# A change to a kernel

A Trainium2 kernel in raw Bass. Each change is traced through the code before it is run; then its result is given, and at the end why.

## The inputs

From the reference program:

~~~python
D_MODEL = 1024
BATCH = 1
SEQ = 1024
DEPTH = 1
N_META = 16
EPS = 1e-6
MLA_HEADS = 8
MLA_NOPE = 64
MLA_ROPE = 32
MLA_V = 64
Q_LORA = 384
KV_LORA = 256
ROPE_BASE = 10000.0
Q_BLOCK = 128
MLA_WIDTH = MLA_HEADS * MLA_V
HG_HEADS = 4
HG_DK = 128
HG_DV = 128
HG_CHUNK = 64
HG_FWIDTH = HG_HEADS * HG_DK
HG_WIDTH = HG_HEADS * HG_DV
N_GROUPS = 8
EXPERTS_PER_GROUP = 8
N_EXPERTS = N_GROUPS * EXPERTS_PER_GROUP
TOP_K = 2
D_EXPERT = 256
MOE_BLOCK = 128
IN_SIZES = (Q_LORA, KV_LORA, MLA_ROPE, HG_FWIDTH, HG_FWIDTH, HG_WIDTH, HG_WIDTH, D_MODEL, D_MODEL)
D_IN = sum(IN_SIZES)
kernel_name = 'hybrid_mla_hgrn2_hiermoe_block'
_drawn_inputs = setup_inputs
def setup_inputs(seed: int = 0) -> dict:
    key = jax.random.key(seed)
    ks = jax.random.split(key, 24)
    f32 = jnp.float32
    def nrm(k, shape, scale):
        return jax.random.normal(k, shape, f32) * scale
    def gain(k, shape):
        return 1.0 + 0.02 * jax.random.normal(k, shape, f32)
    return {
        'x': nrm(ks[0], (BATCH, SEQ, D_MODEL), 1.0),
        'meta_tokens': nrm(ks[1], (N_META, D_MODEL), 1.0),
        'attn_norm': gain(ks[2], (DEPTH, D_MODEL)),
        'w_in': nrm(ks[3], (DEPTH, D_MODEL, D_IN), D_MODEL ** -0.5),
        'q_norm': gain(ks[4], (DEPTH, Q_LORA)),
        'w_uq': nrm(ks[5], (DEPTH, Q_LORA, MLA_HEADS * (MLA_NOPE + MLA_ROPE)), Q_LORA ** -0.5),
        'kv_norm': gain(ks[6], (DEPTH, KV_LORA)),
        'w_ukv': nrm(ks[7], (DEPTH, KV_LORA, MLA_HEADS * (MLA_NOPE + MLA_V)), KV_LORA ** -0.5),
        'lb_table': nrm(ks[8], (DEPTH + 1, HG_FWIDTH), 0.5),
        'hg_norm': gain(ks[9], (DEPTH, HG_WIDTH)),
        'w_br_mla': nrm(ks[10], (DEPTH, MLA_WIDTH, D_MODEL), MLA_WIDTH ** -0.5),
        'w_br_hgrn': nrm(ks[11], (DEPTH, HG_WIDTH, D_MODEL), HG_WIDTH ** -0.5),
        'b_gate': nrm(ks[12], (DEPTH, 2, D_MODEL), 0.02),
        'w_out': nrm(ks[13], (DEPTH, D_MODEL, D_MODEL), D_MODEL ** -0.5),
        'ffn_norm': gain(ks[14], (DEPTH, D_MODEL)),
        'w_group': nrm(ks[15], (DEPTH, D_MODEL, N_GROUPS), D_MODEL ** -0.5),
        'b_group': nrm(ks[16], (DEPTH, N_GROUPS), 0.01),
        'w_route': nrm(ks[17], (DEPTH, D_MODEL, N_EXPERTS), D_MODEL ** -0.5),
        'b_route': nrm(ks[18], (DEPTH, N_EXPERTS), 0.01),
        'w1': nrm(ks[19], (DEPTH, N_EXPERTS, D_MODEL, D_EXPERT), D_MODEL ** -0.5),
        'w3': nrm(ks[20], (DEPTH, N_EXPERTS, D_MODEL, D_EXPERT), D_MODEL ** -0.5),
        'w2': nrm(ks[21], (DEPTH, N_EXPERTS, D_EXPERT, D_MODEL), D_EXPERT ** -0.5),
        'final_norm': gain(ks[22], (D_MODEL,)),
    }
def setup_inputs(seed=0):
    import zlib
    import numpy as np
    out = dict(_drawn_inputs(seed))
    spreads = {}
    factors = {'attn_norm': 3.287,
     'q_norm': 8.0,
     'kv_norm': 8.0,
     'hg_norm': 15.547,
     'b_gate': 6.649,
     'b_group': 36.88,
     'b_route': 39.944,
     'final_norm': 7.975,
     'ffn_norm': 8.0,
     'w_group': 2.729,
     'w_route': 2.915,
     'w1': 2.715}
    for name, (base, spread) in spreads.items():
        noise = np.random.default_rng([zlib.crc32(name.encode()), seed]).standard_normal(out[name].shape)
        drawn = base * np.exp(spread * noise) if base else spread * noise
        out[name] = __import__('jax').numpy.asarray(drawn.astype(out[name].dtype))
    for name, factor in factors.items():
        out[name] = (out[name] * factor).astype(out[name].dtype)
    return out
~~~

## The kernel

This version passes the check below. Parts that the changes do not touch are left out, as marked.

~~~python
from contextlib import ExitStack
import numpy as np
import concourse.bass as bass
from concourse import mybir
F32 = mybir.dt.float32
F32R = mybir.dt.float32r
I32 = mybir.dt.int32
U32 = mybir.dt.uint32
ACT = mybir.ActivationFunctionType
ALU = mybir.AluOpType
AX = mybir.AxisListType
P = 128
D = 1024
DK = D // P
SEQ = 1024
TT = SEQ // P
META = 16
# ... lines 18 to 20 left out
NOPE, VD, HEADS = 64, 64, 8
QH = NOPE + ROPE
# ... lines 23 to 32 left out
GROUPS, PER_GROUP, EXPERTS, DE = 8, 8, 64, 256
ROWS = 4
SLOTS = 1024
CAP = 64
NBUF = 7
XB = 3
PAIRS = EXPERTS // 2
# ... lines 40 to 46 left out
        self.eng, self.sem, self.base, self.k = eng, sem, 0, 0
# ... lines 48 to 69 left out
        self.w1, self.w3, self.w2 = a["w1"], a["w3"], a["w2"]
# ... lines 71 to 78 left out
    def sem(name):
        made.append(nc.alloc_semaphore(name=name))
        return made[-1]
# ... lines 82 to 87 left out
def mm3(pe, out, lh, ll, rh, rl, start, stop):
    pe.matmul(out, lh, rh, start=start, stop=False)
    pe.matmul(out, lh, rl, start=False, stop=False)
    return pe.matmul(out, ll, rh, start=False, stop=stop)
def phase_project(nc, g):
    NCH = SEQ // CH
    NB = 2 * DK
    with ExitStack() as ph:
        sb = lambda n, s, d=F32: ph.enter_context(nc.sbuf_tensor(n, s, d))
        sem = semaphores(nc, ph)
# ... lines 98 to 121 left out
        right = lambda n, sh: g.qkv.enter_context(nc.sbuf_tensor(n, sh, F32, side="right"))
        g.QT, g.KT = right("QT", [QH, HEADS, SEQ]), right("KT", [QH, HEADS, NT])
        g.V = right("V", [P, HEADS, TT + 1, VD])
        on = vt[:, 0:SEQ]
# ... lines 126 to 136 left out
        sum_ok, root_ok, u_ok, u_tr, uh_ok, ul_ok = (sem("h_sum_ok"), sem("h_root_ok"), sem("h_u_ok"), sem("h_u_tr"),
# ... lines 138 to 164 left out
        bank = lambda i, a=0, n=512, rows=P: g.ps[0:rows, i * 512 + a:i * 512 + a + n]
# ... lines 166 to 169 left out
        RB, TB, AB, OB, ZB = 3, 4, 5, 6, 7
# ... lines 171 to 184 left out
        ORDER = [0, TT, 1, 2, 3, 4, 5, 6, 7]
# ... lines 186 to 201 left out
        def _(sp):
# ... lines 203 to 208 left out
            def load_w(J):
# ... lines 210 to 215 left out
                elif kind in "VK":
                    part = kv_src[:, :, :, NOPE:P] if kind == "V" else kv_src[:, :, :, 0:NOPE]
# ... lines 218 to 220 left out
                else:
                    part = q_src[:, :, :, NOPE:QH] if kind == "R" else q_src[:, :, 4 * r:4 * r + 4, 0:NOPE]
# ... lines 223 to 454 left out
        def _(dve):
# ... lines 456 to 541 left out
            def squares_n(z):
# ... lines 543 to 545 left out
                for j in NORM_TILES[z]:
                    dve.wait_ge(raw_ok, sum(len(cols_of(LAT + m)) for m in range(j + 1)))
                    one = raw[j][:, 0:width]
# ... lines 549 to 557 left out
            def normed_n(z):
# ... lines 559 to 561 left out
                for j in NORM_TILES[z]:
                    one = raw[j][:, 0:width]
# ... lines 564 to 679 left out
        def _(pe):
            def flip(n):
# ... lines 682 to 685 left out
                for j in range(DK):
                    last = pe.transpose(turned_u(n, rows)[:, j, :], u[n % 2][0:rows, j::DK], g.ident[0:rows, 0:rows])
# ... lines 688 to 714 left out
            def half(J, n, y):
# ... lines 716 to 724 left out
                for j in range(4 * y, 4 * y + 4):
                    last = mm3(pe, bank(p % 3, 0, m, rows), wh[J % 2][:, j, 0:rows], wl[J % 2][:, j, 0:rows], g.uTh[:, j, col:col + m],
# ... lines 727 to 729 left out
            def head_piece(J, n):
# ... lines 731 to 735 left out
                if kind == "V":
                    rows = P if n < TT else META
                    for j in range(2):
                        last = mm3(pe, bank(p % 3, 0, 512, rows), ckh[:, j, n * P:n * P + rows], ckl[:, j, n * P:n * P + rows],
                                   hi[:, j * 512:(j + 1) * 512], lo[:, j * 512:(j + 1) * 512], j == 0, j == 1)
                elif kind == "K":
                    for j in range(2):
                        cols = slice(j * 512 + n // 3 * P, j * 512 + n // 3 * P + P)
                        last = mm3(pe, bank(p % 3, 0, m), hi[:, cols], lo[:, cols], ckh[:, j, c:c + m], ckl[:, j, c:c + m],
                                   j == 0, j == 1)
                else:
                    for j in range(3):
                        cols = slice(j * 256 + n // 2 * P, j * 256 + n // 2 * P + P)
                        last = mm3(pe, bank(p % 3, 0, m), hi[:, cols], lo[:, cols], cqh[:, j, c:c + m], cql[:, j, c:c + m],
# ... lines 750 to 792 left out
            def turn_values(r):
# ... lines 794 to 796 left out
                for y in range(2):
                    for t in range(4):
                        tt = 4 * y + t
                        last = pe.transpose(bank((RB, ZB)[y], t * P, P), vt[:, META + tt * P:META + (tt + 1) * P], g.ident[:, :])
                    last.then_inc(vtr, 1)
                pe.transpose(bank(AB, 0, P, META), vt[:, 0:META], g.ident[:, :]).then_inc(vtr, 1)
            def turn_results(r, y):
# ... lines 804 to 808 left out
                for t in range(4):
                    last = pe.transpose(bank(RB, t * P, P), ot[:, 4 * y + t, :], g.ident[:, :])
# ... lines 811 to 863 left out
def phase_attention(nc, g):
    with ExitStack() as ph:
        sb = lambda n, s, d=F32: ph.enter_context(nc.sbuf_tensor(n, s, d))
        sem = semaphores(nc, ph)
# ... lines 868 to 883 left out
        PAIRS, REST = HEADS // 2, 2
        S_BANK, T_BANK, O_BANK, R_BANK, RO_BANK, F_BANK = (0, 2), 4, 6, 0, 3, 7
# ... lines 886 to 888 left out
        rows = lambda i: P - META if i == 0 else P
# ... lines 890 to 897 left out
        turned = lambda k, n, m: g.ps[:, (T_BANK + k) * 512:(T_BANK + k) * 512 + n * P].rearrange(
# ... lines 899 to 1001 left out
        def _(dve):
# ... lines 1003 to 1026 left out
            def gated(p):
# ... lines 1028 to 1031 left out
                one = g.br_gate[f % 2][:, 1, q * 512:(q + 1) * 512]
# ... lines 1033 to 1083 left out
        def _(pe):
# ... lines 1085 to 1125 left out
            def fill(h):
# ... lines 1127 to 1132 left out
                for j in (2 * y, 2 * y + 1):
                    last = mm3(pe, fill_bank, g.br_wh[f % 2][:, j, :], g.br_wl[f % 2][:, j, :], g.ohTh[:, j, cols],
# ... lines 1135 to 1183 left out
def expert_loaders(g):
    up = [a[0].rearrange("e (p j) f -> p e j f", j=DK) for a in (g.w1, g.w3)]
    down = g.w2[0].rearrange("e (j p) n -> p e j n", j=2)
    def load_up(eng, e, b):
        for r in range(2):
            eng.dma_start(g.r13[b][:, r, :, :], up[r][:, bass.ds(e, 1), :, :].rearrange("p a j f -> p (a j) f")
                          ).then_inc(g.w_up_in[b], 16)
    def load_down(eng, e, b):
        eng.dma_start(g.r2[b][:, :, :], down[:, bass.ds(e, 1), :, :].rearrange("p a j n -> p (a j) n")
                      ).then_inc(g.w_down_in[b], 16)
    return load_up, load_down
def merge_part(nc, g, sem):
    w, wh, wl, wo, M = g.br_w, g.br_wh, g.br_wl, g.wo_raw, g.M
    wo_in = [sem(f"e_wo_in{b}") for b in range(2)]
    woh_ok, wol_ok = sem("e_woh_ok"), sem("e_wol_ok")
    w_in = [sem(f"e_w_in{b}") for b in range(2)]
    gate_in = [sem(f"e_gate_in{n}") for n in range(DK)]
    wh_ok, wl_ok, mm_ok, g_ok, m_ok = sem("e_wh_ok"), sem("e_wl_ok"), sem("e_mm_ok"), sem("e_g_ok"), sem("e_m_ok")
    g.m_ok, g.wol_ok, g.mm_ok = m_ok, wol_ok, mm_ok
# ... lines 1203 to 1208 stand in the diff
    ORDER = [(n, q) for n in range(DK - 2) for q in range(2)] + [(n, q) for q in range(2) for n in (DK - 2, DK - 1)]
    done = lambda n, q: ORDER.index((n, q)) + 1
    def sync(sp):
# ... lines 1212 to 1215 left out
        def load_gates(n):
            if n >= 4:
                sp.wait_ge(m_ok, done(n - 4, 1) if n < 6 else done(n - 6, 1))
            sp.dma_start(gate[n], g.gates[n * P:(n + 1) * P, :]).then_inc(gate_in[n], 16)
            for q in range(2):
                sp.dma_start(M[q][:, n, :], g.gates[D + n * P:D + (n + 1) * P, q * 512:(q + 1) * 512]).then_inc(gate_in[n], 16)
        def load_out(n):
            if n >= 2:
                sp.wait_ge(wol_ok, n - 1)
            sp.dma_start(wo[n % 2][:, :, :], wo_src[:, 2 * n:2 * n + 2, :]).then_inc(wo_in[n % 2], 16)
# ... lines 1226 to 1241 left out
    def scalar(act):
        def high(n):
            if n >= 2:
                act.wait_ge(mm_ok, done(n - 2, 1))
                act.wait_ge(w_in[n % 2], 16 * ((n - 2) // 2) + 16)
# ... lines 1247 to 1253 stand in the diff
            if n < 6:
                high_out(n - 2)
    def tensor(pe):
        for n, q in ORDER:
            if n:
                pe.wait_ge(wl_ok, n)
            if n >= 4:
                pe.wait_ge(m_ok, done(n - 4, q))
            cols = slice(q * 512, (q + 1) * 512)
            for j in range(4):
                last = mm3(pe, bank(2 * (n % 4) + q), wh[n % 2][:, j, :], wl[n % 2][:, j, :], g.omTh[:, j, cols],
                           g.omTl[:, j, cols], j == 0, j == 3)
            last.then_inc(mm_ok, 1)
    def merge_piece(dve, n, q):
        cols = slice(q * 512, (q + 1) * 512)
        one = gate[n][:, cols]
        if n >= 2:
            dve.wait_ge(gate_in[n], 48)
        dve.wait_ge(mm_ok, done(n, q))
        dve.tensor_tensor(one, one, bank(2 * (n % 4) + q), ALU.mult).then_inc(g_ok, 1)
        dve.wait_ge(g_ok, done(n, q))
        dve.tensor_tensor(M[q][:, n, :], one, other[n][:, cols] if n < 2 else M[q][:, n, :], ALU.add).then_inc(m_ok, 1)
    def merge_low(dve, n):
        dve.wait_ge(wh_ok, n)
# ... lines 1278 to 1284 stand in the diff
def output_part(nc, g, sem):
    with ExitStack() as here:
        mh, ml, x = g.mh, g.ml, g.h_tile
        merged = lambda t: g.M[t // 4][:, :, t % 4 * P:t % 4 * P + P]
        sb = lambda n, s, d=F32: here.enter_context(nc.sbuf_tensor(n, s, d))
        gain, hT = g.norm_gain, g.hT
        u, junk = sb("f_u", [P, D]), sb("f_junk", [P, 512])
        R = GROUPS + EXPERTS
# ... lines 1293 to 1297 left out
        V = [sb(f"f_V{b}", [P, 2, 3, EXPERTS]) for b in range(2)]
# ... lines 1299 to 1303 left out
        xr, xr_in = g.xrow, g.x_in
        cst_in, cst, z_ok, rec_z = sem("f_cst_in"), sem("f_cst"), sem("f_z_ok"), sem("f_rec_z")
        x_in = [sem(f"f_x_in{b}") for b in range(2)]
        h_out = g.h_out = [sem(f"f_h_out{b}") for b in range(2)]
        u_out = sem("f_u_out")
        mh_ok, ml_ok, wr_ok, w_mm, h_ok, ss_ok, s0_ok, rt_ok, u_ok = (
            sem("f_mh_ok"), sem("f_ml_ok"), sem("f_wr_ok"), sem("f_w_mm"), sem("f_h_ok"), sem("f_ss_ok"), sem("f_s0_ok"),
            sem("f_rt_ok"), sem("f_u_ok"))
        h_tr, hT_ok, lg_mm, lg_ok, eg_ok, d_ok, ed_ok, M_ok, ga_ok, Vt_ok, Vg_ok = (
            sem("f_h_tr"), sem("f_hT_ok"), sem("f_lg_mm"), sem("f_lg_ok"), sem("f_eg_ok"), sem("f_d_ok"), sem("f_ed_ok"),
            sem("f_M_ok"), sem("f_ga_ok"), sem("f_Vt_ok"), sem("f_Vg_ok"))
        rk_mm, P_ok, oh_mm, cum_ok, slot_ok, rows_ok, warm_ok, dv, rec_out = (
            sem("f_rk_mm"), sem("f_P_ok"), sem("f_oh_mm"), sem("f_cum_ok"), sem("f_slot_ok"), sem("f_rows_ok"),
            sem("f_warm_ok"), sem("f_dv"), sem("f_rec_out"))
        g.rec_out, g.most_ok = rec_out, sem("f_most_ok")
        bank = lambda i, a=0, n=512: g.ps[:, i * 512 + a:i * 512 + a + n]
        LG = lambda t: bank(6 if t < TT - 1 else 0, 0, R)
        RK, LISTS = bank(6, P, EXPERTS), lambda a, n: bank(7, a, n)
        def sync(sp):
            def load_x(t):
                sp.dma_start(x[t % 2][:, :], g.x[0, t * P:(t + 1) * P, :]).then_inc(x_in[t % 2], 16)
            def store_h(t):
                sp.wait_ge(h_ok, 2 * t + 2)
                sp.dma_start(g.h[t * P:(t + 1) * P, :], x[t % 2][:, :]).then_inc(h_out[t % 2], 16)
            def store_u(t):
                sp.wait_ge(u_ok, t + 1)
# ... lines 1330 to 1334 left out
            sp.dma_start(br[:, 0:GROUPS], g.b_group[0:1, :].to_broadcast([P, GROUPS])).then_inc(cst_in, 16)
            sp.dma_start(br[:, GROUPS:R], g.b_route[0:1, :].to_broadcast([P, EXPERTS])).then_inc(cst_in, 16)
            sp.dma_start(gain[:, :], g.ffn_norm[0:1, :].to_broadcast([P, D])).then_inc(cst_in, 16)
# ... lines 1338 to 1341 left out
            sp.wait_ge(g.m_ok, 2 * DK)
            g.load_up(sp, 0, 0)
# ... lines 1344 to 1349 stand in the diff
                    sp.wait_ge(h_tr, 2 * t + 2)
                    sp.wait_ge(h_out[t % 2], 16 * (t // 2 + 1))
                    load_x(t + 2)
                if t == 0:
                    g.load_down(sp, 1, 1)
                    g.load_down(sp, 2, 2)
                elif t == 1:
                    sp.wait_ge(ml_ok, 4)
                    g.load_up(sp, 2, 2)
# ... lines 1359 to 1373 stand in the diff
            pool.iota(io128[:, :, :], pattern=[[0, 2], [1, EXPERTS]], base=0, channel_multiplier=0,
                      allow_small_or_imprecise_dtypes=True).then_inc(cst, 1)
# ... lines 1376 to 1378 left out
            pool.affine_select(out=upper[:, :], in_=g.ones[:, :], compare_op=ALU.is_gt, fill=0.0, base=0,
# ... lines 1380 to 1388 left out
            pool.memset(xr[0], 0.0).then_inc(z_ok, 1)
            def record(t):
# ... lines 1391 to 1393 left out
                for c in range(2):
                    pool.indirect_dma_start(out=g.table, out_offset=bass.IndirectOffsetOnAxis(ap=g.slot[:, t, c:c + 1], axis=0),
# ... lines 1396 to 1404 stand in the diff
            for i in range(XB - 1):
                pool.indirect_dma_start(out=xr[i], out_offset=None, in_=g.u2,
# ... lines 1407 to 1409 left out
        def scalar(act):
            def split(t):
# ... lines 1412 to 1414 left out
                if t >= 2:
                    act.wait_ge(w_mm, 2 * (t - 2) + 2)
                act.activation(mh[t % 2][:, :, :], merged(t), ACT.Copy).then_inc(mh_ok, 1)
# ... lines 1418 to 1427 left out
            def turned(t, q):
                act.wait_ge(h_tr, 2 * t + q + 1)
                if t:
                    act.wait_ge(lg_mm, t)
                act.activation(hT[:, 4 * q:4 * q + 4, :], bank(4 + q).rearrange("p (j t) -> p j t", j=4), ACT.Copy).then_inc(hT_ok, 1)
            def table(t, func, n):
                if 2 * t + n:
                    act.wait_ge(warm_ok, 2 * t + n)
                act.activation(warm[:, :], g.eps[:, :], func).then_inc(warm_ok, 1)
# ... lines 1437 to 1441 left out
            def valued(t):
                one = V[t % 2]
# ... lines 1444 to 1446 left out
                for k in range(2):
                    act.activation(one[:, k, 0, :], one[:, k, 2, :], ACT.Copy, scale=tok[:, t:t + 1]).then_inc(Vt_ok, 1)
                act.wait_ge(ga_ok, t + 1)
                for k in range(2):
                    act.activation(one[:, k, 1, :], one[:, k, 2, :], ACT.Copy, scale=g.rec[:, t, k, 1:2]).then_inc(Vg_ok, 1)
            split(0)
            split(1)
            table(0, ACT.Sqrt, 0)
            for t in range(TT):
                square(t, 0)
                if t == TT - 1:
                    turned(t, 0)
                square(t, 1)
# ... lines 1460 to 1472 stand in the diff
                dve.wait_ge(mh_ok, t + 1)
                dve.tensor_tensor(ml[t % 2][:, :, :], merged(t), mh[t % 2][:, :, :].bitcast(F32), ALU.subtract).then_inc(ml_ok, 1)
            def add(t, q):
                if q == 0:
                    dve.wait_ge(x_in[t % 2], 16 * (t // 2) + 16)
                dve.wait_ge(w_mm, 2 * t + q + 1)
                cols = slice(q * 512, (q + 1) * 512)
                dve.tensor_tensor(x[t % 2][:, cols], x[t % 2][:, cols], bank(2 * (t % 2) + q), ALU.add).then_inc(h_ok, 1)
            def first_sum(t):
# ... lines 1482 to 1484 left out
                dve.tensor_scalar(st[:, 2:3], st[:, 0:1], 1.0 / D, EPS, ALU.mult, ALU.add).then_inc(s0_ok, 1)
            def scaled(t):
# ... lines 1487 to 1490 left out
                dve.scalar_tensor_tensor(out=u[:, :], in0=x[t % 2][:, :], scalar=sc[:, 14:15], in1=gain[:, :],
                                         op0=ALU.mult, op1=ALU.mult).then_inc(u_ok, 1)
            def choose(t):
                M = V[t % 2]
# ... lines 1495 to 1527 left out
            def place(t):
                M = V[t % 2]
# ... lines 1530 to 1560 left out
            for t in range(TT):
                add(t, 0)
                if t < TT - 1:
                    first_sum(t)
# ... lines 1565 to 1570 stand in the diff
                scaled(t)
                if t + 2 < TT:
# ... lines 1573 to 1578 left out
            halves = [(k, slice(k * CAP, (k + 1) * CAP)) for k in range(2)]
            for k, part in halves:
                dve.tensor_scalar(g.src[part, :], LISTS(0, EXPERTS)[part, k::2], SKIP, None, ALU.add).then_inc(rows_ok, 1)
            for k, part in halves:
                c.mark(dve.tensor_scalar(srcf[part, :], LISTS(0, EXPERTS)[part, k::2], SKIP, None, ALU.add))
            dve.tensor_copy(g.gate[:, :], LISTS(EXPERTS, EXPERTS)).then_inc(rows_ok, 1)
            dve.wait_ge(dv, c.now())
            for k, part in halves:
                dve.scalar_tensor_tensor(out=g.dst[part, :], in0=srcf[part, :], scalar=2.0,
                                         in1=LISTS(2 * EXPERTS, EXPERTS)[part, k::2], op0=ALU.mult, op1=ALU.add).then_inc(rows_ok, 1)
# ... lines 1589 to 1591 left out
        def tensor(pe):
            def quarter(t, n):
# ... lines 1594 to 1596 left out
                        pe.wait_ge(g.wol_ok, DK // 2)
                    pe.wait_ge(ml_ok, t + 1)
# ... lines 1599 to 1606 stand in the diff
                pe.wait_ge(h_ok, 2 * t + q + 1)
                if t:
                    pe.wait_ge(hT_ok, 2 * (t - 1) + q + 1)
                for j in range(4):
                    last = pe.transpose(bank(4 + q, j * P, P), x[t % 2][:, (4 * q + j) * P:(4 * q + j + 1) * P], g.ident[:, :])
                last.then_inc(h_tr, 1)
            def logits(t, q):
                pe.wait_ge(hT_ok, 2 * t + q + 1)
                if q == 0:
                    if t:
                        pe.wait_ge(lg_ok, t)
                    else:
                        pe.wait_ge(wr_ok, DK)
                for j in range(4 * q, 4 * q + 4):
                    last = pe.matmul(LG(t), hT[:, j, :], wr[:, j, :], start=j == 0, stop=j == DK - 1)
                if q:
                    last.then_inc(lg_mm, 1)
            def ranks(t):
# ... lines 1625 to 1628 left out
                pe.matmul(RK, g.ones[:, :], Mcum[:, :], start=False, stop=True).then_inc(rk_mm, 1)
# ... lines 1630 to 1661 left out
            pe.matmul(RK, g.ones[:, :], Mcum[:, :], start=True, stop=True).then_inc(rk_mm, 1)
    return sync, gpsimd, scalar, vector, tensor
def experts_part(nc, g, sem):
    HALF = DE // 2
    LATE = (SLOTS // CAP - 1) * EXPERTS
    with ExitStack() as here:
        sb = lambda n, s, d=F32: here.enter_context(nc.sbuf_tensor(n, s, d))
        x, x_in = g.xrow, g.x_in
        xT = [sb(f"m_xT{b}", [P, DK, P]) for b in range(2)]
        sig = [sb(f"m_sig{b}", [P, HALF]) for b in range(2)]
# ... lines 1672 to 1679 stand in the diff
        late_x, late_y = x[0][0:CAP, :], y[0][0:CAP, :]
        late_sig, late_prod, late_hid = (t[0:CAP, 0:DE] for t in (x[1], x[2], y[1]))
        late_xT, late_hT = xT[0][:, :, 0:CAP], hT
        rec, late_rows = sb("v_rec", [CAP, ROWS]), sb("v_rows", [CAP, ROWS], I32)
# ... lines 1684 to 1699 left out
        bank = lambda i, a=0, n=512, r0=0, r1=P: g.ps[r0:r1, i * 512 + a:i * 512 + a + n]
        late_bank = lambda i, a=0, n=512, rows=P: g.ps[0:rows, i * 512 + a:i * 512 + a + n]
        turned = lambda i, n: late_bank(i, 0, n * CAP).rearrange("p (j t) -> p j t", j=n)
        UP_BANK, X_BANK, Y_BANK, H_BANK = 0, 2, 4, 6
        def late_blocks(eng, body):
            eng.wait_ge(g.most_ok, 1)
            most = eng.value_load(g.most[0:1, 0:1], min_val=0, max_val=SLOTS)
            with eng.If(most > CAP):
                with eng.Fori(1, SLOTS // CAP) as c:
                    with eng.If(most > c * CAP):
                        with eng.Fori(0, EXPERTS) as e:
                            body((c - 1) * EXPERTS + e, e, c)
# ... lines 1712 to 1714 left out
                    eng.sem_inc(g.settled, 1)
                eng.sem_inc(g.settled, 1)
# ... lines 1717 to 1727 stand in the diff
                sp.dma_start(h[t], g.h[t * P:(t + 1) * P, :]).then_inc(h_in, 16)
            sp.wait_ge(dn_mm, EXPERTS - NBUF + 1)
            sp.dma_start(gain, g.final_norm[None, :].to_broadcast([P, D])).then_inc(gain_in, 16)
            sp.wait_ge(dn_mm, EXPERTS)
            table = g.table.rearrange("(e b s) r -> e b s r", e=EXPERTS, s=CAP)
            up = [a[0].rearrange("e (p j) f -> p e j f", j=DK) for a in (g.w1, g.w3)]
            down = g.w2[0].rearrange("e (p j) n -> p e j n", j=2)
            def late(k, e, c):
                sp.wait_ge(v_turn, k + 1)
                sp.dma_start(rec[:, :], table[bass.ds(e, 1), bass.ds(c, 1), :, :].rearrange("a b s r -> (a b s) r")
                             ).then_inc(v_rec_in, 16)
                for r in range(2):
                    sp.dma_start(g.r13[0][:, r, :, :], up[r][:, bass.ds(e, 1), :, :].rearrange("p a j f -> p (a j) f")
                                 ).then_inc(v_up_in, 16)
                sp.dma_start(g.r2[0][:, :, :], down[:, bass.ds(e, 1), :, :].rearrange("p a j n -> p (a j) n")
# ... lines 1743 to 1748 stand in the diff
                sp.wait_ge(o_ok, t + 1)
# ... lines 1750 to 1757 stand in the diff
                    if n >= XB:
                        pool.wait_ge(x_tr, n - XB + 1)
                    settle(pool, g)
                    pool.indirect_dma_start(out=x[n % XB], out_offset=None, in_=g.u2,
                                            in_offset=bass.IndirectOffsetOnAxis(ap=g.src[:, n:n + 1], axis=0),
                                            bounds_check=SEQ - 1, oob_is_err=False).then_inc(x_in[n % XB], 16)
                if i >= 1:
                    n = i - 1
                    pool.wait_ge(y_ok, 4 * n + 4)
                    settle(pool, g)
                    pool.indirect_dma_start(out=g.y, out_offset=bass.IndirectOffsetOnAxis(ap=g.dst[:, n:n + 1], axis=0),
# ... lines 1769 to 1778 stand in the diff
                                        in_offset=bass.IndirectOffsetOnAxis(ap=late_rows[:, 2:3], axis=0),
                                        bounds_check=SEQ - 1, oob_is_err=False).then_inc(v_x_in, 16)
# ... lines 1781 to 1789 left out
        def scalar(act):
            def copied(i):
                act.wait_ge(x_tr, i + 1)
                if i >= 2:
                    act.wait_ge(up_mm, 2 * (i - 2) + 2)
# ... lines 1795 to 1818 stand in the diff
                    act.activation(late_xT[:, 4 * q:4 * q + 4, :], turned(X_BANK + q, 4), ACT.Copy).then_inc(v_xT_ok, 1)
                act.wait_ge(v_up_mm, k + 1)
                act.activation(late_sig[:, :], late_bank(UP_BANK, 0, DE, CAP), ACT.Sigmoid).then_inc(v_sig_ok, 1)
                act.wait_ge(v_h_tr, k + 1)
                act.activation(late_hT[:, :, :], turned(H_BANK, 2), ACT.Copy).then_inc(v_hT_ok, 1)
                for q in range(2):
                    act.wait_ge(v_dn_mm, 2 * k + q + 1)
                    act.activation(late_y[:, q * 512:(q + 1) * 512], late_bank(Y_BANK + q, rows=CAP), ACT.Copy,
                                   scale=rec[:, 1:2]).then_inc(v_y_ok, 1)
            late_blocks(act, late)
            for t in range(TT):
# ... lines 1830 to 1832 left out
                act.activation(st[:, 1, t:t + 1], st[:, 0, t:t + 1], ACT.Sqrt, scale=1.0 / D, bias=g.eps[:, :]).then_inc(rt_ok, 1)
        def vector(dve):
            for e in range(EXPERTS):
# ... lines 1836 to 1839 left out
                dve.wait_ge(h_tr, e + 1)
                dve.tensor_copy(hT[:, :, :], bank(H_BANK + e % 2, 0, P).rearrange("p (j t) -> p j t", j=2)).then_inc(hT_ok, 1)
            def late(k, e, c):
                dve.wait_ge(v_rec_in, 16 * k + 16)
                dve.tensor_copy(late_rows[:, :], rec[:, :]).then_inc(v_rows_ok, 1)
                dve.wait_ge(v_sig_ok, k + 1)
# ... lines 1846 to 1851 stand in the diff
            for t in range(TT + 1):
                if t < TT:
# ... lines 1854 to 1863 left out
        def tensor(pe):
            def turn(i):
                pe.wait_ge(x_in[i % XB], 16 * (i // XB) + 16)
                settle(pe, g)
                if i:
                    pe.wait_ge(xT_ok, 2 * i)
# ... lines 1870 to 1882 stand in the diff
                                            start=j == 0, stop=j == DK - 1)
# ... lines 1884 to 1900 stand in the diff
                    pe.transpose(bank(H_BANK + e % 2, 0, P), hid[:, :], g.ident[:, :]).then_inc(h_tr, 1)
            def late(k, e, c):
                pe.wait_ge(v_x_in, 16 * k + 16)
                settle(pe, g)
                for q in range(2):
                    for j in range(4):
                        ins = pe.transpose(late_bank(X_BANK + q, j * CAP, CAP), late_x[:, 4 * q + j::DK], g.ident[0:CAP, 0:CAP])
# ... lines 1908 to 1930 left out
        sem = semaphores(nc, ph)
# ... lines 1932 to 1957 left out
def program(nc, a, out):
# ... lines 1959 to 1963 left out
    g.table = nc.dram_tensor("slots", [EXPERTS * SLOTS, ROWS], F32, kind="Internal").ap()
    with ExitStack() as keep:
        g.most = keep.enter_context(nc.sbuf_tensor("most", [P, 1], I32))
        g.ident = keep.enter_context(nc.sbuf_tensor("ident", [P, P], F32))
        g.ones = keep.enter_context(nc.sbuf_tensor("ones", [P, P], F32))
# ... lines 1969 to 1973 left out
        g.ps = keep.enter_context(nc.psum_tensor("ps", [P, 8 * 512], F32))
# ... lines 1975 to 1978 left out
        g.uTh = g.uT.enter_context(nc.sbuf_tensor("uTh", [P, DK, NT], F32R, side="right"))
# ... lines 1980 to 1994 left out
        right = lambda n, sh, d=F32: late.enter_context(nc.sbuf_tensor(n, sh, d, side="right"))
        place = lambda n, sh, d=F32: left(late, n, sh, d)
        up, down = (lambda b: place(f"r13_{b}", [P, 2, DK, DE])), (lambda b: place(f"r2_{b}", [P, 2, D]))
        with ExitStack() as early:
            g.M = [left(early, f"e_M{q}", [P, DK, 512]) for q in range(2)]
        r13 = {b: up(b) for b in (2, 3)}
        r13[0], r13[1] = up(0), up(1)
        r2 = {b: down(b) for b in (0, 1, 2)}
# ... lines 2003 to 2005 left out
        with ExitStack() as early:
            g.mh, g.ml = [], []
            for b in range(2):
                g.mh.append(left(early, f"f_mh{b}", [P, DK, P], F32R))
                g.ml.append(left(early, f"f_ml{b}", [P, DK, P], F32R))
        r2[3], r2[6] = down(3), down(6)
        with ExitStack() as early:
            g.h_tile = [left(early, f"f_x{b}", [P, D]) for b in range(2)]
            g.norm_gain, g.hT = left(early, "f_gain", [P, D]), left(early, "f_hT", [P, DK, P])
        g.y_first = [place(f"m_y{b}", [P, D]) for b in range(2)]
        g.xrow = [t[:, :] for t in [rows_0] + [place(f"rows{b}", [P, D]) for b in range(1, XB)]]
# ... lines 2017 to 2028 stand in the diff
        g.load_up, g.load_down = expert_loaders(g)
        phase_experts(nc, g)
        late.close()
_INPUTS = ["x", "meta_tokens", "attn_norm", "w_in", "q_norm", "w_uq", "kv_norm", "w_ukv", "lb_table", "hg_norm",
           "w_br_mla", "w_br_hgrn", "b_gate", "w_out", "ffn_norm", "w_group", "b_group", "w_route", "b_route",
           "w1", "w3", "w2", "final_norm"]
# ... lines 2035 to 2054 left out
~~~

## The check

Each version is built for the chip and then run in the instruction-level simulator with its race detector on. The run must end, and the outputs must be finite and agree with the reference within bounds. A version can fail by a data race, a semaphore race, a deadlock, NaN or inf, wrong values, a read of memory that it has not written, or a refusal by the build. The simulator fills memory that was never written with NaN and refuses most reads of bytes that still belong to an earlier tile.

## Change 1, to the kernel above

~~~diff
--- before.py
+++ after.py
@@ -1203,6 +1203,7 @@
     bank = lambda i: g.ps[:, i * 512:(i + 1) * 512]
     w_src = g.w_br_mla[0].rearrange("(j p) n -> p j n", p=P)
     wo_src = g.w_out[0].rearrange("(j p) n -> p j n", p=P)
+    by_half = lambda one: one[:, :, :].rearrange("p j (q n) -> p q j n", q=2)
     other = [g.br_gate[n][:, 1, :] for n in range(2)]
     gate = [g.br_gate[0][:, 0, :], g.br_gate[1][:, 0, :], g.h_tile[0][:, :], g.h_tile[1][:, :],
             g.br_gate[0][:, 0, :], g.br_gate[1][:, 0, :], other[0], other[1]]
@@ -1247,7 +1248,7 @@
             act.activation(wh[n % 2][:, :, :], w[n % 2][:, :, :], ACT.Copy).then_inc(wh_ok, 1)
         def high_out(n):
             act.wait_ge(wo_in[n % 2], 16 * (n // 2) + 16)
-            act.activation(g.woh[:, 2 * n:2 * n + 2, :], wo[n % 2][:, :, :], ACT.Copy).then_inc(woh_ok, 1)
+            act.activation(g.woh[:, :, 2 * n:2 * n + 2, :], by_half(wo[n % 2]), ACT.Copy).then_inc(woh_ok, 1)
         high(1)
         for n in range(2, DK):
             high(n)
@@ -1278,7 +1279,7 @@
         dve.tensor_tensor(wl[n % 2][:, :, :], w[n % 2][:, :, :], wh[n % 2][:, :, :].bitcast(F32), ALU.subtract).then_inc(wl_ok, 1)
     def merge_low_out(dve, n):
         dve.wait_ge(woh_ok, n + 1)
-        dve.tensor_tensor(g.wol[:, 2 * n:2 * n + 2, :], wo[n % 2][:, :, :], g.woh[:, 2 * n:2 * n + 2, :].bitcast(F32),
+        dve.tensor_tensor(g.wol[:, :, 2 * n:2 * n + 2, :], by_half(wo[n % 2]), g.woh[:, :, 2 * n:2 * n + 2, :].bitcast(F32),
                           ALU.subtract).then_inc(wol_ok, 1)
     g.merge_piece, g.merge_low, g.merge_low_out = merge_piece, merge_low, merge_low_out
     return sync, scalar, tensor
@@ -1344,6 +1345,9 @@
             g.load_down(sp, 0, 0)
             g.load_up(sp, 1, 1)
             for t in range(TT - 1):
+                if t == TT - 2:
+                    sp.wait_ge(w_mm, 2 * TT - 2)
+                    g.load_down(sp, 3, 3)
                 store_h(t)
                 store_u(t)
                 if t + 2 < TT:
@@ -1359,15 +1363,16 @@
                 elif t == 5:
                     sp.wait_ge(ml_ok, TT)
                     g.load_up(sp, 3, 3)
+            sp.wait_ge(w_mm, 2 * TT - 1)
+            g.load_up(sp, 4, 4)
+            g.load_up(sp, 5, 5)
             sp.wait_ge(w_mm, 2 * TT)
-            g.load_down(sp, 3, 3)
             store_u(TT - 1)
-            g.load_up(sp, 4, 4)
+            g.load_down(sp, 4, 4)
+            g.load_down(sp, 5, 5)
             store_h(TT - 1)
-            g.load_down(sp, 4, 4)
-            for b in range(5, NBUF):
-                g.load_up(sp, b, b)
-                g.load_down(sp, b, b)
+            g.load_up(sp, 6, 6)
+            g.load_down(sp, 6, 6)
         def gpsimd(pool):
             pool.iota(io8[:, :], pattern=[[1, 8]], base=0, channel_multiplier=0,
                       allow_small_or_imprecise_dtypes=True).then_inc(cst, 1)
@@ -1396,9 +1401,7 @@
                                             in_=g.rec[:, t, c, :], in_offset=None).then_inc(rec_out, 16)
             for t in range(TT - 1):
                 record(t)
-            pool.wait_ge(u_ok, TT)
-            pool.memset(xr[1], 0.0).then_inc(z_ok, 1)
-            pool.wait_ge(z_ok, XB - 1)
+            pool.wait_ge(z_ok, XB)
             pool.wait_ge(rows_ok, 2)
             pool.wait_ge(u_out, 16 * TT)
             settle(pool, g)
@@ -1460,13 +1463,17 @@
                 root(t)
                 if t < TT - 1:
                     turned(t, 0)
-                turned(t, 1)
+                    turned(t, 1)
                 if t + 2 < TT:
                     split(t + 2)
                 table(t, ACT.Exp, 1)
                 shares(t)
+                table(t, ACT.Sqrt, 2)
                 valued(t)
-                table(t, ACT.Sqrt, 2)
+            act.wait_ge(u_ok, TT)
+            act.activation(xr[1], g.ones[:, 0:1].to_broadcast([P, D]), ACT.Copy, scale=0.0).then_inc(z_ok, 1)
+            act.wait_ge(lg_mm, TT)
+            act.activation(xr[2], g.ones[:, 0:1].to_broadcast([P, D]), ACT.Copy, scale=0.0).then_inc(z_ok, 1)
         def vector(dve):
             c = Steps(dve, dv)
             def low(t):
@@ -1565,6 +1572,9 @@
                 add(t, 1)
                 if t == TT - 1:
                     first_sum(t)
+                    dve.wait_ge(h_tr, 2 * TT)
+                    dve.wait_ge(lg_mm, TT - 1)
+                    dve.tensor_copy(hT[:, 4:8, :], bank(5).rearrange("p (j t) -> p j t", j=4)).then_inc(hT_ok, 1)
                 if t:
                     place(t - 1)
                     slots(t - 1)
@@ -1599,8 +1609,8 @@
                 if n % 2 == 0 and t >= 2:
                     pe.wait_ge(h_ok, 2 * (t - 2) + q + 1)
                 for j in range(4 * (n % 2), 4 * (n % 2) + 4):
-                    last = mm3(pe, bank(2 * b + q), mh[b][:, j, :], ml[b][:, j, :], g.woh[:, j, q * 512:(q + 1) * 512],
-                               g.wol[:, j, q * 512:(q + 1) * 512], j == 0, j == DK - 1)
+                    last = mm3(pe, bank(2 * b + q), mh[b][:, j, :], ml[b][:, j, :], g.woh[:, q, j, :], g.wol[:, q, j, :],
+                               j == 0, j == DK - 1)
                 if n % 2:
                     last.then_inc(w_mm, 1)
             def turn(t, q):
@@ -1672,8 +1682,8 @@
         y = g.y_first + [sb(f"m_y{b}", [P, D]) for b in range(2, XB)]
         prod, hid = sb("m_prod", [P, HALF]), sb("m_hid", [P, HALF])
         hT = sb("m_hT", [P, 2, CAP])
-        x_zero = sem("m_x_zero")
         y_out = [sem(f"m_y_out{b}") for b in range(XB)]
+        last_in = sem("m_last_in")
         x_tr, xT_ok, up_mm, sig_ok, prod_ok, hid_ok = (sem("m_x_tr"), sem("m_xT_ok"), sem("m_up_mm"), sem("m_sig_ok"),
                                                        sem("m_prod_ok"), sem("m_hid_ok"))
         h_tr, hT_ok, dn_mm, y_ok = sem("m_h_tr"), sem("m_hT_ok"), sem("m_dn_mm"), sem("m_y_ok")
@@ -1717,11 +1727,19 @@
             with eng.Else():
                 eng.sem_inc(g.settled, 1)
         def sync(sp):
-            for e in range(NBUF, EXPERTS):
+            for e in range(NBUF, EXPERTS - 1):
                 sp.wait_ge(up_mm, e - NBUF + 1)
                 g.load_up(sp, e, e % NBUF)
                 sp.wait_ge(dn_mm, e - NBUF + 1)
                 g.load_down(sp, e, e % NBUF)
+            sp.wait_ge(dn_mm, EXPERTS - NBUF)
+            g.load_down(sp, EXPERTS - 1, (EXPERTS - 1) % NBUF)
+            sp.wait_ge(up_mm, EXPERTS - NBUF)
+            for part, done in enumerate((g.w_up_in[(EXPERTS - 1) % NBUF], last_in)):
+                for r, a in enumerate((g.w1, g.w3)):
+                    rows = slice(part * DK // 2, (part + 1) * DK // 2)
+                    sp.dma_start(g.r13[(EXPERTS - 1) % NBUF][:, r, rows, :],
+                                 a[0, EXPERTS - 1].rearrange("(p j) f -> p j f", j=DK)[:, rows, :]).then_inc(done, 16)
             for t in range(TT):
                 if t % 4 == 0:
                     sp.wait_ge(up_mm, EXPERTS - NBUF + 1 + t // 4)
@@ -1743,6 +1761,8 @@
                              ).then_inc(v_down_in, 16)
             late_blocks(sp, late)
             sp.wait_ge(all_out, 1)
+            for b in range(XB):
+                sp.wait_ge(y_out[b], 16 * len(range(b, PAIRS, XB)))
             for t in range(TT):
                 sp.dma_start(pair[t], y_src[t * P:(t + 1) * P, :, :]).then_inc(pair_in[t], 16)
             for t in range(TT):
@@ -1750,8 +1770,6 @@
                 sp.dma_start(g.out[0, t * P:(t + 1) * P, :], pair[t][:, 0, :]).then_inc(stored, 16)
             sp.wait_ge(stored, 16 * TT)
         def gpsimd(pool):
-            pool.memset(x[XB - 1], 0.0).then_inc(x_zero, 1)
-            pool.wait_ge(x_zero, 1)
             for i in range(PAIRS + 1):
                 n = i + XB - 1
                 if n < PAIRS:
@@ -1769,10 +1787,10 @@
                                             in_=y[n % XB][:, :], in_offset=None,
                                             bounds_check=2 * SEQ - 1, oob_is_err=False).then_inc(y_out[n % XB], 16)
             pool.wait_ge(g.rec_out, 32 * TT)
-            for b in range(XB):
-                pool.wait_ge(y_out[b], 16 * len(range(b, PAIRS, XB)))
             pool.sem_inc(v_turn, 1)
             def late(k, e, c):
+                for b in range(XB):
+                    pool.wait_ge(y_out[b], 16 * len(range(b, PAIRS, XB)))
                 pool.wait_ge(v_rows_ok, k + 1)
                 settle(pool, g)
                 pool.indirect_dma_start(out=late_x, out_offset=None, in_=g.u2,
@@ -1795,24 +1813,28 @@
                 for q in range(2):
                     act.activation(xT[i % 2][:, 4 * q:4 * q + 4, :], bank(X_BANK + q).rearrange("p (j t) -> p j t", j=4),
                                    ACT.Copy).then_inc(xT_ok, 1)
+            def results(e):
+                i, k = e // 2, e % 2
+                if k == 0 and i >= XB:
+                    act.wait_ge(y_out[i % XB], 16 * (i // XB))
+                elif k == 0 and i < 2:
+                    act.wait_ge(g.h_out[i], 16 * (TT // 2))
+                act.wait_ge(dn_mm, e + 1)
+                for q in range(2 if e < EXPERTS - 1 else 1):
+                    act.activation(y[i % XB][CAP * k:CAP * (k + 1), q * 512:(q + 1) * 512],
+                                   bank(Y_BANK + e % 2, 0, 512, CAP * q, CAP * (q + 1)), ACT.Copy,
+                                   scale=g.gate[CAP * q:CAP * (q + 1), e:e + 1]).then_inc(y_ok, 1)
             copied(0)
             for e in range(EXPERTS + 1):
+                if e == EXPERTS - 1:
+                    results(e - 1)
                 if e < EXPERTS:
                     act.wait_ge(up_mm, e + 1)
                     act.activation(sig[e % 2][:, :], bank(UP_BANK + e % 2, 0, HALF), ACT.Sigmoid).then_inc(sig_ok, 1)
                 if e % 2 == 0 and e // 2 + 1 < PAIRS:
                     copied(e // 2 + 1)
-                if e >= 1:
-                    i, k = (e - 1) // 2, (e - 1) % 2
-                    if k == 0 and i >= XB:
-                        act.wait_ge(y_out[i % XB], 16 * (i // XB))
-                    elif k == 0 and i < 2:
-                        act.wait_ge(g.h_out[i], 16 * (TT // 2))
-                    act.wait_ge(dn_mm, e)
-                    for q in range(2):
-                        act.activation(y[i % XB][CAP * k:CAP * (k + 1), q * 512:(q + 1) * 512],
-                                       bank(Y_BANK + (e + 1) % 2, 0, 512, CAP * q, CAP * (q + 1)), ACT.Copy,
-                                       scale=g.gate[CAP * q:CAP * (q + 1), e - 1:e]).then_inc(y_ok, 1)
+                if e >= 1 and e != EXPERTS - 1:
+                    results(e - 1)
             def late(k, e, c):
                 for q in range(2):
                     act.wait_ge(v_x_tr, 2 * k + q + 1)
@@ -1846,6 +1868,11 @@
                 dve.tensor_tensor(late_prod[:, :], late_sig[:, :], late_bank(UP_BANK, 0, DE, CAP), ALU.mult).then_inc(v_prod_ok, 1)
                 dve.wait_ge(v_prod_ok, k + 1)
                 dve.tensor_tensor(late_hid[:, :], late_prod[:, :], late_bank(UP_BANK, DE, DE, CAP), ALU.mult).then_inc(v_hid_ok, 1)
+            e, i = EXPERTS - 1, PAIRS - 1
+            dve.wait_ge(dn_mm, EXPERTS)
+            dve.wait_ge(y_out[i % XB], 16 * (i // XB))
+            dve.tensor_scalar(y[i % XB][CAP:P, 512:D], bank(Y_BANK + e % 2, 0, 512, CAP, P), g.gate[CAP:P, e:e + 1], None,
+                              ALU.mult).then_inc(y_ok, 1)
             late_blocks(dve, late)
             dve.wait_ge(gain_in, 16)
             dve.wait_ge(h_in, 16 * TT)
@@ -1870,13 +1897,28 @@
                 for j in range(DK):
                     ins = pe.transpose(bank(X_BANK + j // 4, j % 4 * P, P), x[i % XB][:, j::DK], g.ident[:, :])
                 ins.then_inc(x_tr, 1)
+            def down(e):
+                b = e % NBUF
+                pe.wait_ge(g.w_down_in[b], 16 * (e // NBUF) + 16)
+                pe.wait_ge(hT_ok, e + 1)
+                if e >= 2:
+                    pe.wait_ge(y_ok, 2 * e - 2)
+                for j in range(2):
+                    for f in range(2):
+                        ins = pe.matmul(bank(Y_BANK + e % 2, 0, 512, CAP * f, CAP * (f + 1)), hT[:, j, :],
+                                        g.r2[b][:, j, 512 * f:512 * (f + 1)], start=j == 0, stop=j == 1)
+                ins.then_inc(dn_mm, 1)
             turn(0)
             for e in range(EXPERTS + 1):
+                if e == EXPERTS - 1:
+                    down(e - 1)
                 if e < EXPERTS:
                     b, i, k = e % NBUF, e // 2, e % 2
                     pe.wait_ge(g.w_up_in[b], 32 * (e // NBUF) + 32)
                     pe.wait_ge(xT_ok, 2 * i + 2)
                     for j in range(DK):
+                        if e == EXPERTS - 1 and j == DK // 2:
+                            pe.wait_ge(last_in, 32)
                         for f in range(2):
                             ins = pe.matmul(bank(UP_BANK + e % 2, 0, DE, CAP * f, CAP * (f + 1)).rearrange("p (r f) -> p r f", r=2),
                                             xT[i % 2][:, j, CAP * k:CAP * (k + 1)], g.r13[b][:, :, j, HALF * f:HALF * (f + 1)],
@@ -1884,17 +1926,8 @@
                     ins.then_inc(up_mm, 1)
                 if e % 2 == 0 and e // 2 + 1 < PAIRS:
                     turn(e // 2 + 1)
-                if e >= 1:
-                    b = (e - 1) % NBUF
-                    pe.wait_ge(g.w_down_in[b], 16 * ((e - 1) // NBUF) + 16)
-                    pe.wait_ge(hT_ok, e)
-                    if e >= 3:
-                        pe.wait_ge(y_ok, 2 * e - 4)
-                    for j in range(2):
-                        for f in range(2):
-                            ins = pe.matmul(bank(Y_BANK + (e + 1) % 2, 0, 512, CAP * f, CAP * (f + 1)), hT[:, j, :],
-                                            g.r2[b][:, j, 512 * f:512 * (f + 1)], start=j == 0, stop=j == 1)
-                    ins.then_inc(dn_mm, 1)
+                if e >= 1 and e != EXPERTS - 1:
+                    down(e - 1)
                 if e < EXPERTS:
                     pe.wait_ge(hid_ok, e + 1)
                     settle(pe, g)
@@ -2017,12 +2050,11 @@
         g.src, g.dst, g.gate = right("src", [P, PAIRS], I32), right("dst", [P, PAIRS], I32), right("gate", [P, EXPERTS])
         g.rec, g.slot = right("rec", [P, TT, 2, ROWS]), right("slot", [P, TT, 2], I32)
         with ExitStack() as early:
-            g.woh = early.enter_context(nc.sbuf_tensor("woh", [P, DK, D], F32R, side="right"))
-            g.wol = early.enter_context(nc.sbuf_tensor("wol", [P, DK, D], F32R, side="right"))
-        for b in (4, 5, 6):
-            r13[b] = right(f"r13_{b}", [P, 2, DK, DE])
-            if b < 6:
-                r2[b] = right(f"r2_{b}", [P, 2, D])
+            g.woh = early.enter_context(nc.sbuf_tensor("woh", [P, 2, DK, 512], F32R, side="right"))
+            g.wol = early.enter_context(nc.sbuf_tensor("wol", [P, 2, DK, 512], F32R, side="right"))
+        r13[6], r13[4] = right("r13_6", [P, 2, DK, DE]), right("r13_4", [P, 2, DK, DE])
+        r2[4], r2[5] = right("r2_4", [P, 2, D]), right("r2_5", [P, 2, D])
+        r13[5] = right("r13_5", [P, 2, DK, DE])
         g.r13, g.r2 = [r13[b] for b in range(NBUF)], [r2[b] for b in range(NBUF)]
         g.w_up_in = [keep.enter_context(nc.semaphore(f"w_up_in{b}")) for b in range(NBUF)]
         g.w_down_in = [keep.enter_context(nc.semaphore(f"w_down_in{b}")) for b in range(NBUF)]
~~~

### Trace

1. Hunks in order.
- `by_half` views a `wo` tile [P,2,1024] as [P,2,2,512]. `high_out` (ScalarE) and `merge_low_out` (VectorE) write `g.woh` and `g.wol` in layout [q][j][512].
- `sync` of the output part: `load_down(3)` moves to t=6 behind `w_mm` 14, ups 4 and 5 go behind `w_mm` 15, and the rest behind 16.
- GpSimd loses the `u_ok` wait and the memset of `xr[1]`, and waits `z_ok` 3.
- ScalarE drops `turned(7,1)`, moves one table load, and zeroes `xr[1]` and `xr[2]`. VectorE takes over the bank 5 copy to `hT[:,4:8]`.
- `quarter` reads the new layout.
- Experts: `x_zero` goes and `last_in` comes. The up weights of expert 63 load in two parts, and `y_out` waits move. `results` and `down` become functions with a changed order at 63, and half of the last result goes to VectorE.
- Right-side placement becomes r13_6, r13_4, r2_4, r2_5, r13_5.

2. Layout. Source element (j, q*512+n) goes to `woh[:, q, 2n'+j, n]`, and `quarter` reads `g.woh[:, q, j, :]` with j 0..7. The values match the old columns. Each operand has at most three free dims, contiguous inside, so ScalarE and a three-pattern `tensor_tensor` can express it. Both tensors keep 32 KiB.

3. Do the right-side tiles overlay what the new waits protect? With top T in KiB, woh is [T-32,T): q=0 lower, q=1 upper. wol is [T-64,T-32): q=0 at [T-64,T-48). r13_6 (16) takes woh q=1 and r13_4 takes woh q=0. r2_4 and r2_5 (8 each) take wol q=1, and r13_5 takes wol q=0. Ups 4 and 5 wait `w_mm` 15, the end of quarter pair (7, q=0), the last q=0 read. `load_down` 4 and 5 and `load_up` 6 follow `w_mm` 16. The total is 64 KiB before and after.

4. `load_down(3)` at t=6. Left side: mh0, ml0, mh1, ml1 are 4 KiB each, so r2[3] covers mh0 and ml0, and r2[6] covers mh1 and ml1. `w_mm` 14 means tiles 0..6 are multiplied. Tile 6 was the last in b=0, and tile 7 uses b=1. Could this wait block SP from something that quarter(6) needs? `load_x(7)` was issued at t=5, and `store_u(5)` is already out. Quarter(6) needs `h_ok` of tile 4. No cycle.

5. Zeroing. m_y0 and m_y1 lie on f_x0 and f_x1, rows1 on `f_gain`, rows2 on `f_hT`. `act.wait_ge(u_ok, TT)` covers the last read of `gain` in `scaled(7)`. `act.wait_ge(lg_mm, TT)` covers the last read of `hT` in `logits(7,1)`. The source is `g.ones` times 0.0, finite. `z_ok` gets one from GpSimd and two from ScalarE, and `pool.wait_ge(z_ok, XB)` wants all three. The gather into x[2] at i=0 in the experts part follows on the same queue after that wait, so the removed `x_zero` is replaced. The removed `u_ok` wait is covered by `z_ok` and `u_out` 128.

6. `hT_ok` now has two incrementing engines. PE waits 15 for `logits(7,0)` and 16 for `logits(7,1)`. Could VectorE's increment arrive as number 15 before ScalarE's `turned(7,0)`? The copy follows `first_sum(7)`, which consumes the sums of `square(7,0)` and `square(7,1)`. `turned(7,0)` stands between those squares on ScalarE, a strict FIFO by the Trainium skill's engine queue description. Lines 1482 to 1484, with the wait on `ss_ok`, are left out, but the tensor_scalar on `st[:, 0:1]` is a sum of both halves. On that basis ScalarE's increment is first.

7. The same copy: does it overwrite hT of tile 6 or read bank 5 early? `lg_mm` 7 means `logits(6,1)` is finished; `h_tr` 16 means both turns of tile 7 are done. Turn(7,1) needs `h_ok` 16 from add(7,1), already issued ahead on VectorE, and `hT_ok` 14. Whether PE has a wait on `place(6)` before turn(7,1) stands in lines 1630 to 1661, left out. Nothing printed shows such a cycle. PE next writes bank 5 in `down(1)`, after its own wait of `hT_ok` 16.

8. Table order: `table(t, Sqrt, 2)` waits `warm_ok` 2t+2, and the Exp table before it supplies that. `valued` uses only Copy, which every set holds.

9. Expert 63 weights. The loop stops at 62. Buffer 63%7=0 was last used by expert 56, so `dn_mm` 57 and `up_mm` 57 free it. `w_up_in[0]` takes nine loads of 32 (experts 0..56), 288, plus 32 = 320, and PE waits 32*9+32=320. Rows 4..7 raise `last_in` to 32, waited before j=4. Slices are [P,4,256] on both sides.

10. Order at 63. PE runs down(62), up(63), transpose(63), then down(63) in trip 64. Down(62) needs `hT_ok` 63, from transpose(62) in trip 62, and `y_ok` 122, met by results(60). ScalarE's results(62) waits `dn_mm` 63 before sigmoid(63). That `dn_mm` needs nothing from sigmoid(63). Down(63) needs `y_ok` 124, given by results(61) in trip 62. Trip 1 gives down(0) and results(0); a middle trip 30 gives 29 with `y_ok` 56, as before.

11. Final half result. VectorE waits `dn_mm` 64 and `y_out[1]` 160. Tiles 1,4,...,28 are ten scatters, so y[1] is free. It writes `y[1][64:128, 512:]` from rows 64:128 of bank 5 with `gate[64:128, 63]`, the q=1 case of the old loop. ScalarE reads rows 0:64 of that bank. The Trainium skill's PSUM page allows two engines in different quadrants of one bank, so this is no collision.

12. `y_ok` from two engines. ScalarE gives 126+1=127, VectorE one, total 128. VectorE's can come only after down(63), itself behind 124. The remaining waits are at most 124 (GpSimd's for n=30) or 128, which takes every increment. No wait for 125 to 127 exists, so their order does not matter.

13. `y_out` waits moved. Without late blocks, SP waits every `y_out` before reading `y_src`: 11, 11 and 10 scatters. With them, GpSimd waits inside `late` before its gather. ScalarE's and VectorE's writes to x[1], x[2], y[0], y[1] follow `v_x_in` through PE. `rec_out` still precedes `v_turn`. The lines that define and raise `all_out` are left out.

14. No printed line gives a fault. The riskiest access is VectorE's write of `hT[:, 4:8, :]` with a shared `hT_ok`; its place after `first_sum(7)` together with `dve.wait_ge(lg_mm, TT - 1)` closes it. Hidden PE order in step 7 is the residual risk. The forecast is a pass.

Verdict before the run: it passes the check (chance of passing: 80 in 100).

### Result

The version failed with a semaphore race.

~~~text
SemaphoreRace: DVE (I-10003) increments semaphore 157:f_hT_ok from 15 to 16 and is not ordered after PE (I-11445)'s wait for it >= 15, which can be met by Activation (I-8828) (incremented it to 15) and also by this update: on hardware the wait may pass after either.
~~~

## Trying a fix

PE waits `hT_ok` >= 15 in `logits(7,0)`; ScalarE's `turned(7,0)` should supply 15. The change lets VectorE raise the same semaphore after its bank 5 copy. Nothing orders that update after the wait or after ScalarE's 15th increment: `h_tr` 16 and `lg_mm` 7 come from PE. Step 6 relied on `first_sum(7)` needing both squares. For earlier tiles, however, it stands between `add(t, 0)` and `add(t, 1)`, so it likely waits only for `square(t, 0)`, which precedes `turned(7,0)`. VectorE could therefore supply 15 while `hT[:, 0:4]` is unwritten. The copy's increment must follow ScalarE's; a VectorE wait for `hT_ok` 15 before the copy does that and keeps the split work. The shared `z_ok` is awaited in full at 3, and VectorE's `y_ok` follows 124 through `down(63)`, so neither needs mending.

~~~diff
--- before.py
+++ after.py
@@ -1575,4 +1575,5 @@
                     dve.wait_ge(h_tr, 2 * TT)
                     dve.wait_ge(lg_mm, TT - 1)
+                    dve.wait_ge(hT_ok, 2 * TT - 1)
                     dve.tensor_copy(hT[:, 4:8, :], bank(5).rearrange("p (j t) -> p j t", j=4)).then_inc(hT_ok, 1)
                 if t:
~~~

All 15 ScalarE increments now precede VectorE's, so PE's wait for 15 is met only after `turned(7,0)`, and the final count stays 16. The new wait should not deadlock: `turned(7,0)` needs `h_tr` 15 and `lg_mm` 7, which VectorE's existing waits already require, and its place after `square(7,0)` on ScalarE is reached before `first_sum(7)` can end. No space changes. The remaining risk is a second fault hidden by this one, in the moved weight loads or the expert tail. Chance of passing: 87 in 100.

The patched version passed the check.

The pass bears out that ordering VectorE's update after ScalarE's 15 increments removes the race; the patched version was not run on a chip. The patch cures the fault and gives up the overlap of the bank 5 copy with `turned(7,0)`. "The copy's increment must follow ScalarE's" is too strong: following PE's wait would also do. What `first_sum(7)` awaits was guessed from left-out lines. No printed line shows another place to mend.

## Why change 1 failed

For a wait for at least a count, an increment that the wait did not count is safe when it is ordered after the wait, or after the increments that the wait counted. It races when it is ordered after neither and the wait can be met by it in place of a counted one. The check's report therefore also speaks against the order of the two producers that step 6 assumed.

Before the change both halves of tile 7 were copied by `turned` on ScalarE, so one engine in order made both counts, and the higher could not arrive first.

A chip would be harmed only if the copy's increment could land before `turned(7, 0)`: the count would be 15 with `hT[:, 0:4, :]` still old. VectorE's waits for PE leave that open, since PE's turns can be done while ScalarE has not finished its copy. Whether the timing ever allows it is unclear (not run).

The trace in hindsight. Step 6 asked the right question, "Could VectorE's increment arrive as number 15 before ScalarE's `turned(7,0)`?", and answered it from lines 1482 to 1484, which are left out. It read `st[:, 0:1]` as "a sum of both halves". The printed loop spoke against that: for earlier tiles `first_sum(t)` comes before `add(t, 1)`, so a wait there for the second square would likely never be met. Without it, ScalarE's FIFO says nothing about VectorE's place, and the question had to stay open.

Step 14 then named the shared `hT_ok` as the riskiest point and closed it with the place after `first_sum(7)` and `dve.wait_ge(lg_mm, TT - 1)`. The first rests on the same unprinted wait. The second protects the old `hT` data and says nothing about ScalarE's new copy.

Step 12's sharing of `y_ok` does stand in the patched version. There VectorE's increment follows `down(63)`, behind PE's wait for 124, so 124 is reached without it, and the wait for 128 needs every increment.

To carry over. When the last increment of a counted semaphore moves to another engine, check each lower wait: either that count is already reached before the moved increment can occur, or the wait itself must be ordered ahead of it. Rest the order of the two producers on a printed wait, not on a guess at what a left-out line waits for.
